# A change to a kernel

A Trainium2 kernel in raw Bass. Each change is traced through the code before it is run; then its result is given, and at the end why.

## The inputs

From the reference program:

~~~python
D_MODEL = 1024
BATCH = 1
SEQ = 256
DEPTH = 2
HEAD_DIM = 64
ATTN_SCALE = HEAD_DIM ** -0.5
ROPE_THETA = 10000.0
Q_BLOCK = 128
NEG_INF = -1e30
NORM_EPS = 1e-6
A_HEADS = D_MODEL // (4 * HEAD_DIM)
A_KV_HEADS = max(1, A_HEADS // 2)
A_WINDOW = 128
B_HEADS = D_MODEL // (4 * HEAD_DIM)
B_KV_HEADS = 1
CMP_STRIDE = 16
CMP_LEN = 2 * CMP_STRIDE
CMP_HIDDEN = 4 * HEAD_DIM
SLC_LEN = 64
SLC_TOPK = 16
NSA_WINDOW = 512
SLC_FORCED_SCORE = 1e9
C_HEAD_DIM = 128
C_HEADS = D_MODEL // (2 * C_HEAD_DIM)
CONV_WIDTH = 4
GDN_CHUNK = 64
D_FF_RAW = -(-8 * D_MODEL // 3)
D_FF = -(-D_FF_RAW // 256) * 256
A_Q = A_HEADS * HEAD_DIM
A_KV = A_KV_HEADS * HEAD_DIM
B_Q = B_HEADS * HEAD_DIM
B_KV = B_KV_HEADS * HEAD_DIM
B_GATES = 3 * B_HEADS
C_QK = C_HEADS * C_HEAD_DIM
MIX_WIDTH = A_Q + B_Q + C_QK
IN_SPLITS = (A_Q, A_KV, A_KV, B_Q, B_KV, B_KV, B_KV, B_KV, B_KV, B_KV, B_GATES, 3 * C_QK, C_QK, C_HEADS, C_HEADS)
IN_WIDTH = sum(IN_SPLITS)
N_HEADS = 16
A_HEADS_2 = 8
def setup_inputs(seed=0):
    out = dict(first_inputs(seed))
    for name, value in second_inputs(seed + 1).items():
        if name != "x":
            out[name + "_2"] = value
    return out
def setup_inputs(seed=0):
    import zlib
    import numpy as np
    out = dict(_drawn_inputs(seed))
    spreads = {}
    factors = {'attn_sinks': 5.828,
     'cmp_pe_k': 8.0,
     'cmp_pe_v': 3.861,
     'idx_k_norm_2': 3.211,
     'ffn_norm_2': 2.752,
     'conv_b_2': 2.769,
     'final_norm_2': 2.835}
    for name, (base, spread) in spreads.items():
        noise = np.random.default_rng([zlib.crc32(name.encode()), seed]).standard_normal(out[name].shape)
        drawn = base * np.exp(spread * noise) if base else spread * noise
        out[name] = jnp.asarray(drawn.astype(out[name].dtype))
    for name, factor in factors.items():
        out[name] = (out[name] * factor).astype(out[name].dtype)
    return out
~~~

## The kernel

This version passes the check below. Parts that the changes do not touch are left out, as marked.

~~~python
import concourse.bass as bass
from concourse import mybir
from contextlib import ExitStack
F32 = mybir.dt.float32
ALU = mybir.AluOpType
ACT = mybir.ActivationFunctionType
AX = mybir.AxisListType
P = 128
S = 256
QT = S // P
D = 1024
KT = D // P
HD = 64
NG = 4
L1 = 2
# ... lines 16 to 21 stand in the diff
NEG = -1e30
N_CMP = S // 16 - 1
CMP_PAIRS = 16
# ... lines 25 to 33 stand in the diff
V1W = 668
V2 = dict(norm_attn=(0, 8), norm_ffn=(8, 8), conv_w=(16, 132), conv_b=(148, 44))
V2W = 192
CN = dict(cos=(0, 256), sin=(256, 256), ident=(512, 128), rot=(640, 128), ones=(768, 128), halves=(896, 128),
          upper=(1024, 128), strict=(1152, 128), levels=(1280, 896), causal0=(2176, 128), band1=(2304, 256),
          causal1=(2560, 256), cmp_mask=(2816, 30), cmp_valid=(2846, 30), final1=(2876, 8), final2=(2884, 8),
          knorm=(2892, 1), eps=(2893, 1))
CNW = 2894
class Chain:
    def __init__(self, eng, sem):
        self.eng, self.sem, self.n = eng, sem, 0
    def mark(self, ins):
        self.n += 1
        ins.then_inc(self.sem, 1)
# ... lines 48 to 52 left out
def hybrid_then_mixture(nc, xT, c, vec1, vec2, consts, dist, table, ada, w_mix, w_tok, w_cmp, w_out, w_gu, w_dn,
                        even_in, even_tail, odd_in, w_o2, w_up2, w_dn2, y, bias_dram,
                        bias_wide):
    phases = {}
    count = dict(chunk=0, event=0, tile=0)
    chunk_end = []
    def phase(name, chunks, events, tiles):
        phases[name] = dict(n0=count["chunk"], e0=count["event"], t0=count["tile"], chunks=chunks)
        for ev in events:
            count["event"] += ev
            chunk_end.append(count["event"])
# ... lines 64 to 73 stand in the diff
    phase("even", 8, [4, 4, 2, 4, 4, 2, 4, 4], 28)
    phase("tail", 1, [3], 3)
    phase("o0", 2, [4] * 2, 8)
# ... lines 77 to 86 left out
    with ctx:
        def sb(name, shape):
            return ctx.enter_context(nc.sbuf_tensor(name, shape, F32))
        def sem(name):
            return ctx.enter_context(nc.semaphore(name))
        ring = sb("ring", [P, SLOTS, KT * CH])
# ... lines 93 to 95 left out
        v1 = sb("v1", [P, L1, V1W])
        v2 = sb("v2", [P, 2, V2W])
        cn = sb("cn", [P, CNW])
# ... lines 99 to 120 stand in the diff
                size *= n
            flat = arena[:, at:at + size]
# ... lines 123 to 140 left out
        knT = view(8704, NCH, GD)
# ... lines 142 to 149 left out
        U = view(10240, NCH, GD)
# ... lines 151 to 157 left out
        raw = view(21056, 8, S)
        dist_sb = view(21056, 2, BIAS_W)[0:33]
        tab_rows = view(21824, 2, BIAS_W)[0:16]
        rot = view(11264, 7, S)
        xpe = view(16384, 2, CMP_PAIRS * N_CMP).rearrange("p a (k n) -> p a k n", k=CMP_PAIRS)
# ... lines 163 to 172 left out
        bank = ctx.enter_context(nc.psum_tensor("bank", [P, 8, 512], F32))
        def vec(l, name):
            at, n = V1[name]
            return v1[:, l, at:at + n]
        def vec_b(l, name):
            at, n = V2[name]
            return v2[:, l, at:at + n]
        def const(name):
            at, n = CN[name]
            return cn[:, at:at + n]
        ident = const("ident")
        upper = const("upper")
        def over(ap, n):
            return ap.rearrange("p (a m) -> p a m", a=1).to_broadcast([ap.shape[0], n, ap.shape[1]])
# ... lines 187 to 197 stand in the diff
        hn_ready = sem("hn_ready")
        h_ready = sem("h_ready")
# ... lines 200 to 203 left out
        xpe_ready = sem("xpe_ready")
# ... lines 205 to 213 left out
        probs_ready = sem("probs_ready")
        trans_ready = sem("trans_ready")
        pt_ready = sem("pt_ready")
        pv_done = sem("pv_done")
        o_evac = sem("o_evac")
# ... lines 219 to 258 left out
        dve_chain = sem("dve_chain")
        act_chain = sem("act_chain")
        pool_chain = sem("pool_chain")
        units = []
# ... lines 263 to 266 left out
        LO, HI = slice(0, HD), slice(HD, P)
# ... lines 268 to 322 left out
        def evacs_before(u):
            return sum(units[i]["end"] for i in range(u))
        def key_tiles(u):
            w = units[u]["w"]
            return [(kt, min(P, w - kt * P)) for kt in range((w + P - 1) // P)]
# ... lines 328 to 336 stand in the diff
                sp.dma_start(ring[:, n % SLOTS, 0:size], src).then_inc(slot_in[n % SLOTS], 16)
            def load_phase(name, src, per_chunk, size):
                ph = phases[name]
                n0, e0, chunks = ph["n0"], ph["e0"], ph["chunks"]
                turns = (chunks - SLOTS) // SLOTS if per_chunk else 0
                for j in range(min(SLOTS, chunks)):
                    load(n0 + j, src[j], size)
                if turns > 1:
                    with sp.Fori(0, turns) as i:
                        for j in range(SLOTS):
                            sp.wait_ge(gemm_ready, i * (SLOTS * per_chunk) + e0 + per_chunk * (j + 1))
                            sp.dma_start(ring[:, (n0 + j) % SLOTS, 0:size].rearrange("p (a n) -> p a n", a=1),
                                         src[bass.ds(i * SLOTS + SLOTS + j, 1)].rearrange("a p n -> p a n"))\
                                .then_inc(slot_in[(n0 + j) % SLOTS], 16)
                    done = SLOTS * (turns + 1)
                else:
                    done = min(SLOTS, chunks)
                for j in range(done, chunks):
# ... lines 355 to 364 stand in the diff
                    sp.dma_start(bias_wide, bass.AP(tensor=bias_dram.tensor, offset=0,
                                                    ap=[[BIAS_W, 32], [0, P], [1, BIAS_W]])).then_inc(wide_out, 16)
                load_phase(f"gu{l}", w_gu[l], 4, full)
                load_phase(f"dn{l}", w_dn[l], 1, FT * P)
            sp.wait_ge(wide_out, 16)
            sp.wait_ge(gemm_freed, phases["gu1"]["t0"])
            for a in range(2):
                skewed = bass.AP(tensor=bias_wide.tensor, offset=a * 16 * P * BIAS_W + P - 1,
                                 ap=[[BIAS_W - 1, P], [P * BIAS_W, 16], [1, S]])
                sp.dma_start(bias2[:, a, :, :], skewed).then_inc(bias_in, 16)
# ... lines 375 to 387 left out
        def _(pe):
            def chunk_in(n):
                pe.wait_ge(slot_in[n % SLOTS], 16 * (n // SLOTS + 1))
# ... lines 391 to 396 left out
            def weights(n, cols):
                return ring[:, n % SLOTS, 0:KT * cols].rearrange("p (k n) -> p k n", k=KT)
            def channel_tile(out, w, col, src):
                for k in range(KT):
                    last = nc.tensor.matmul(out, w[:, k, col:col + P], src[:, k, :], start=(k == 0), stop=(k == KT - 1))
                last.then_inc(gemm_ready, 1)
            def token_tile(out, w, lo, hi, src, qt):
# ... lines 404 to 406 left out
                last.then_inc(gemm_ready, 1)
            def norm_sums(n):
                for k in range(KT):
                    if k % 2 == 0:
                        pe.wait_ge(sq_ready, 4 * n + k // 2 + 1)
# ... lines 412 to 431 stand in the diff
                    U = units[u]
                    if u >= 2:
                        pe.wait_ge(logits_done, u - 1)
                    for s in range(NG):
                        last = nc.tensor.matmul(bank[:, 2 * (u % 2) + s // 2, (s % 2) * S:(s % 2) * S + U["w"]],
                                                U["q"][s], U["k"][s], start=True, stop=True)
                    last.then_inc(scores_ready, 1)
                def transposes(u):
                    pe.wait_ge(probs_ready, u + 1)
                    if u >= 1:
                        pe.wait_ge(pt_ready, u)
# ... lines 443 to 449 stand in the diff
                    pe.wait_ge(pt_ready, u + 1)
                    if U["start"] and evacs_before(u):
                        pe.wait_ge(o_evac, evacs_before(u))
                    tiles = key_tiles(u)
                    for lo, hi, v in U["pv"]:
                        for kt, n in tiles:
                            last = nc.tensor.matmul(
# ... lines 457 to 468 stand in the diff
                u_end = stages[f"hybrid{l}"][1]
                def group(j, srcs, done):
                    if j >= 4:
                        pe.wait_ge(gt_copied, done)
                    for i, src in enumerate(srcs):
                        last = nc.tensor.transpose(bank[:, j % 4, i * P:i * P + P], src, ident)
                    last.then_inc(gt_ready, 1)
                pe.wait_ge(silu_ready, 3 * (l + 1))
# ... lines 477 to 489 stand in the diff
                    + [[qn[:, 4 * cc + i, :] for i in range(4)] for cc in range(2)] + [[qd[:, i, :] for i in range(4)]]
# ... lines 491 to 499 stand in the diff
                for lv in range(LEVELS):
                    pe.wait_ge(mb_ready, l * LEVELS + lv + 1)
                    for half in range(2):
                        if lv:
                            pe.wait_ge(x_upd, l * 2 * LEVELS + 2 * (lv - 1) + half + 1)
                        for i in range(4):
                            ch = 4 * half + i
# ... lines 507 to 512 stand in the diff
                            ch = 4 * half + i
                            if lv < LEVELS - 1:
# ... lines 515 to 539 left out
                for i in range(GH):
                    nc.tensor.matmul(bank[:, 6, i * P:i * P + P], qdT[:, i, :], st[:, i, :], start=True, stop=False)
# ... lines 542 to 547 stand in the diff
            def projection(name, src, tiles_from):
                ph = phases[name]
# ... lines 550 to 553 left out
                    channel_tile(bank[:, j % 4, 0:S], weights(ph["n0"] + j // 4, CH), (j % 4) * P, src)
            def up(name):
                ph = phases[name]
                n0, t0 = ph["n0"], ph["t0"]
                def one(j, arrived, free):
                    w = weights(n0 + j, CH)
                    pe.wait_ge(slot_in[(n0 + j) % SLOTS], arrived)
# ... lines 561 to 564 left out
                pe.wait_ge(gemm_freed, t0)
# ... lines 566 to 570 left out
            def down(name):
                ph = phases[name]
                n0, t0 = ph["n0"], ph["t0"]
                for j in range(KT):
                    chunk_in(n0 + j)
                    tile_free(name, j)
                    w = ring[:, (n0 + j) % SLOTS, 0:FT * P].rearrange("p (k n) -> p k n", k=FT)
                    for k in range(FT):
# ... lines 579 to 591 stand in the diff
                for j in range(22):
                    if j < 20:
# ... lines 594 to 598 left out
                        channel_tile(bank[:, j % 4, 0:S], weights(ph["n0"] + j // 4, CH), (j % 4) * P, h)
                        if j >= 8 and j < 14:
                            t = j - 8
                            pe.wait_ge(gemm_freed, ph["t0"] + t + 1)
# ... lines 603 to 610 left out
                        token_tile(bank[:, j % 4, :], weights(ph["n0"] + 5, CH), 0, CH, h, j - 20)
# ... lines 612 to 614 left out
                    token_tile(bank[:, (22 + qt) % 4, 0:TOKW], weights(phases[f"tok{l}"]["n0"], TOKW), 0, TOKW, h, qt)
# ... lines 616 to 705 left out
        def _(act):
            ch = Chain(act, act_chain)
            def norm_squares(n):
                for j in range(4):
                    if norm_input[n]:
                        act.wait_ge(gemm_freed, phases[norm_input[n]]["t0"] + 2 * j + 2)
# ... lines 712 to 718 left out
            def norm_shift(n, l, part):
# ... lines 720 to 726 stand in the diff
                nc.scalar.activation(dst, src, func).then_inc(gemm_freed, 1)
# ... lines 728 to 740 stand in the diff
                    if u >= 2:
                        act.wait_ge(pv_done, u - 1)
                    for kt, m in key_tiles(u):
# ... lines 744 to 752 stand in the diff
                def group(j, dst):
# ... lines 754 to 760 left out
                nc.scalar.activation(small[:, 88:92], vec(l, "a_log"), ACT.Exp).then_inc(g_fun, 1)
                act.wait_ge(g_arg, 5 * l + 2)
                nc.scalar.activation(small[:, 64:64 + NCH], small[:, 64:64 + NCH], ACT.Ln).then_inc(g_fun, 1)
                act.wait_ge(g_arg, 5 * l + 3)
                nc.scalar.activation(small[:, 128:144], small[:, 128:144], ACT.Sqrt, bias=const("eps")).then_inc(g_fun, 1)
# ... lines 766 to 796 left out
                nc.scalar.activation(small[:, 152:160], small[:, 144:152], ACT.Sqrt, bias=const("eps"), scale=1.0 / GD)\
# ... lines 798 to 805 stand in the diff
            act.wait_ge(tab_copied, 2)
            act.dma_start(bias_dram.rearrange("a h d -> h a d"), tab_rows[:, :, :]).then_inc(tab_out, 16)
            n = 0
            for l in range(L1):
# ... lines 810 to 813 left out
                e0 = phases[f"in{l}"]["e0"]
# ... lines 815 to 854 left out
            for l, name in enumerate(("even", "odd")):
# ... lines 856 to 894 left out
                with act.Fori(0, 11) as i:
# ... lines 896 to 903 left out
                    for b in range(2):
                        act.wait_ge(gemm_freed, i * 4 + ph["t0"] + 2 * b + 2)
# ... lines 906 to 909 left out
        def _(dve):
            V = nc.vector
            ch = Chain(dve, dve_chain)
            def normalise(n, scale, out, sig):
                dve.wait_ge(std_ready, n + 1)
                ch(V.reciprocal(rstd[:, :], std[:, :]))
                for k in range(KT):
                    V.scalar_tensor_tensor(out=out[:, k, :], in0=x[:, k, :], scalar=scale[:, k:k + 1], in1=rstd[:, :],
                                           op0=ALU.mult, op1=ALU.mult).then_inc(sig, 1)
# ... lines 919 to 929 stand in the diff
                        ch(V.tensor_tensor(out, out, U["sel"], ALU.add))
                    red = V.tensor_reduce(out=negm[:, b, :], in_=out, op=ALU.max, axis=AX.X, negate=True)
                    if U["sink"] is not None:
                        ch(red)
                        ch(V.scalar_tensor_tensor(out=negm[:, b, :], in0=U["sink"], scalar=-1.0, in1=negm[:, b, :],
                                                  op0=ALU.mult, op1=ALU.min))
# ... lines 936 to 945 stand in the diff
                    if U["gate"] is not None:
# ... lines 947 to 949 left out
                def evac(u):
                    U = units[u]
# ... lines 952 to 954 left out
                    for s, rows, tile in U["evac"]:
# ... lines 956 to 964 stand in the diff
                        evac(u - 1)
            def delta_net(l):
                a = small[:, 64:64 + NCH]
                relu = small[:, 72:72 + NCH]
                ea, g, gc = small[:, 88:92], small[:, 96:96 + NCH], small[:, 104:104 + NCH]
# ... lines 970 to 976 left out
                V.tensor_copy(a, small[:, 80:88]).then_inc(g_arg, 1)
# ... lines 978 to 980 left out
                V.tensor_scalar(a, a, 1.0, None, ALU.add).then_inc(g_arg, 1)
# ... lines 982 to 986 left out
                V.tensor_copy(gB, along(g, P)).then_inc(g_ready, 1)
                dve.wait_ge(gt_copied, 15 * l + 4)
                for qk in range(2):
                    ch(V.tensor_tensor(sq_tok, tok[:, qk], tok[:, qk], ALU.mult))
                    last = V.tensor_reduce(out=rqk[:, NCH * qk:NCH * qk + NCH], in_=sq_tok, op=ALU.add, axis=AX.X)
# ... lines 992 to 998 stand in the diff
                for cc in range(2):
# ... lines 1000 to 1017 left out
                ch.mark(V.tensor_tensor(kd, kn[:, 0:GH], along(ekd[:, 0:GH], GD), ALU.mult))
                V.tensor_tensor(qd, qn[:, GH:NCH], along(eg[:, GH:NCH], GD), ALU.mult).then_inc(scaled, 1)
# ... lines 1020 to 1026 stand in the diff
                V.tensor_tensor(MT, MT, over(const("strict"), NCH), ALU.mult).then_inc(mt_ready, 1)
                for lv in range(LEVELS):
                    for half in range(2):
                        hs = slice(4 * half, 4 * half + 4)
                        if lv == 0:
                            dve.wait_ge(mb_ready, l * LEVELS + 1)
                            dve.wait_ge(t1_ready, l * 2 * LEVELS + half + 1)
                            ps = bank[:, half, :].rearrange("p (a n) -> p a n", a=4)
                            V.tensor_tensor(X[:, hs], over(ident, 4), ps, ALU.subtract)
                            V.tensor_tensor(XT[:, hs], over(ident, 4), MbT[:, 0, hs], ALU.subtract).then_inc(x_upd, 1)
                        else:
                            dve.wait_ge(dx_ready, l * 2 * (LEVELS - 1) + 2 * (lv - 1) + half + 1)
                            if lv < LEVELS - 1:
                                ps = bank[:, 2 + half, :].rearrange("p (a n) -> p a n", a=4)
                                V.tensor_tensor(X[:, hs], X[:, hs], ps, ALU.subtract)
                            ps = bank[:, 4 + half, :].rearrange("p (a n) -> p a n", a=4)
# ... lines 1043 to 1051 left out
                for cc in range(2):
                    cs = slice(GH * cc, GH * cc + GH)
                    ps = bank[:, 4 + 2 * cc, :].rearrange("p (a n) -> p a n", a=4)
# ... lines 1055 to 1057 left out
                V.tensor_tensor(o_n, o_n, z.rearrange("p c (h n) -> p (c h) n", h=GH), ALU.mult).then_inc(on_ready, 1)
            def residual(name, gate):
                ph = phases[name]
                for k in range(KT):
                    dve.wait_ge(gemm_ready, ph["e0"] + k + 1)
                    ps = bank[:, k % 4, 0:S]
                    if gate is None:
                        ins = V.tensor_tensor(x[:, k, :], x[:, k, :], ps, ALU.add)
                    else:
# ... lines 1067 to 1085 stand in the diff
                    dve.wait_ge(rot_ready, 6 * l + t + 1)
                    ch.mark(V.tensor_tensor(tmp[:, 0, :], raw[:, t, :], const("cos"), ALU.mult))
                    ch(V.tensor_tensor(tmp[:, 1, :], bank[:, 4 + t % 2, 0:S], const("sin"), ALU.mult))
                    V.tensor_tensor(rot[:, t, :], tmp[:, 0, :], tmp[:, 1, :], ALU.add).then_inc(rope_done, 1)
# ... lines 1090 to 1095 stand in the diff
                    for tap in range(4):
                        if tap:
                            ch.wait()
                        for t in range(4 * part, 4 * part + 4):
                            src, wt = conv_in[:, t, tap:tap + S], cw[:, tap, t:t + 1]
                            if tap == 0:
                                ins = V.tensor_scalar(conv[:, t, :], src, wt, None, ALU.mult)
                            else:
                                ins = V.scalar_tensor_tensor(out=conv[:, t, :], in0=src, scalar=wt, in1=conv[:, t, :],
                                                             op0=ALU.mult, op1=ALU.add)
                            if tap == 3 and t % 4 == 3:
# ... lines 1107 to 1127 stand in the diff
                        dve.wait_ge(sg_ready, i * 2 + FT * l + b + 1)
                        dve.wait_ge(gemm_ready, i * 4 + ph["e0"] + 2 * b + 2)
                        V.tensor_tensor(act_T[:, bass.ds(i * 2 + b, 1), :],
# ... lines 1131 to 1137 stand in the diff
            for l, name in enumerate(("even", "odd")):
                normalise(n, vec_b(l, "norm_attn"), h, h_ready)
                if l == 0:
                    dve.wait_ge(ki_std, 1)
                    ch(V.reciprocal(rstd[:, :], std[:, :]))
                    V.scalar_tensor_tensor(out=qk2[:, 24, :], in0=qk2[:, 24, :], scalar=const("knorm"), in1=rstd[:, :],
                                           op0=ALU.mult, op1=ALU.mult).then_inc(ki_ready, 1)
                    ch(V.tensor_scalar(wi, wi, 16 ** -0.5, None, ALU.mult))
                    for i in range(QT * 4):
                        qt, g, w = i // 4, i % 4, P * (i // 4 + 1)
                        dve.wait_ge(ix_relu, i + 1)
                        for s in range(NG):
                            col = wi[:, qt, NG * g + s:NG * g + s + 1]
                            src = rel[:, i % 2, s, 0:w]
                            if g == 0 and s == 0:
                                ins = V.tensor_scalar(score[:, qt, 0:w], src, col, None, ALU.mult)
                            else:
                                ins = V.scalar_tensor_tensor(out=score[:, qt, 0:w], in0=src, scalar=col,
# ... lines 1156 to 1174 left out
                with dve.Fori(0, 11) as i:
# ... lines 1176 to 1188 left out
                    for b in range(2):
                        dve.wait_ge(sg_ready, i * 2 + FT * (L1 + l) + b + 1)
                        dve.wait_ge(gemm_freed, i * 4 + ph["t0"] + 2 * b + 2)
# ... lines 1192 to 1199 left out
        def _(pool):
            ch = Chain(pool, pool_chain)
            G = nc.gpsimd
# ... lines 1203 to 1209 stand in the diff
                    if U.get("valid") is not None:
                        ch(ins)
                        ins = G.tensor_tensor(out, out, U["valid"], ALU.mult)
                    ins.then_inc(probs_ready, 1)
            for l in range(L1):
                attention(f"hybrid{l}")
                pool.wait_ge(mt_ready, l + 1)
                for lv in range(LEVELS):
# ... lines 1218 to 1220 left out
                    G.tensor_tensor(MbT[:, lv % 2], MT, over(lm, NCH), ALU.mult).then_inc(mb_ready, 1)
# ... lines 1222 to 1254 left out
    dist = np.zeros((33, 2, BIAS_W), f)
    seen = d >= 0
    for a in range(2):
        dist[bucket[seen], a, np.nonzero(seen)[0]] = 1.0
    dist[32, 0] = np.where(seen, 0.0, NEG)
    times = ((d <= 128) * 1 + (d % 4 == 0) + (d % 16 == 0)) * seen
    dist[32, 1] = np.where(times > 0, np.log(np.maximum(times, 1)), NEG)
    return parts, dist
def kernel(**inputs):
# ... lines 1264 to 1272 left out
    def chunks(w, width):
        return np.stack([pack(w[:, c:c + width]) for c in range(0, w.shape[1], width)])
    def pairs(w):
        lo, hi = w[:, :DFF].reshape(-1, FT, P), w[:, DFF:].reshape(-1, FT, P)
        return np.stack([lo, hi], axis=2).reshape(w.shape[0], 2 * DFF)
    def wide(v):
        return np.broadcast_to(v[None, :], (P, v.size))
    w_mix, w_tok, vec1 = [], [], []
# ... lines 1281 to 1295 left out
    vec2 = []
# ... lines 1297 to 1301 left out
    parts, dist = shape_constants()
    knorm = a["idx_k_norm_2"][0]
    parts.update(final1=cols(a["final_norm"]), final2=cols(a["final_norm_2"]),
                 knorm=np.concatenate([knorm, knorm])[:, None])
    consts = np.concatenate([np.asarray(parts[n], np.float32) for n in CN], axis=1)
    table = np.concatenate([a["rel_bias_2"].reshape(32, 4, 4)[:, :, slots].reshape(32, 16), np.ones((1, 16), np.float32)])
    even = a["w_in_even_2"][0]
    wi = even[:, 4160:4176].reshape(D, 4, 4)[:, :, slots].reshape(D, 16)
    ki = even[:, 4096:4160]
# ... lines 1311 to 1317 stand in the diff
        w_dn=np.stack([chunks(a["w_down"][l], P) for l in range(L1)]),
        even_in=chunks(even[:, 0:4096], CH), even_tail=pack(np.concatenate([ki, ki, wi], axis=1)),
# ... lines 1320 to 1332 left out
~~~

## The check

Each version is built for the chip and then run in the instruction-level simulator with its race detector on. The run must end, and the outputs must be finite and agree with the reference within bounds. A version can fail by a data race, a semaphore race, a deadlock, NaN or inf, wrong values, a read of memory that it has not written, or a refusal by the build. The simulator fills memory that was never written with NaN and refuses most reads of bytes that still belong to an earlier tile.

## Change 1, to the kernel above

~~~diff
--- before.py
+++ after.py
@@ -16,6 +16,9 @@
 DFF = 2816
 FT = DFF // P
 CH = 512
+ADA_L = 6 * D // CH
+ADA = L1 * ADA_L
+ADA_FIRST = 2 * D // CH
 SLOTS = 3
 EPS = 1e-6
 SCALE = HD ** -0.5
@@ -25,9 +28,12 @@
 GH = 4
 GD = 128
 NCH = QT * GH
+DEPTH = 3
 LEVELS = 7
 TOKW = 276
 GATES, A_COL, B_COL = 256, 268, 272
+KQ_BANKS = (4, 5, 6, 3)
+MOD_COL = 256
 BIAS_W = 384
 V1 = dict(norm_mix=(0, 8), norm_ffn=(8, 8), ada_b=(16, 48), conv=(64, 48), gnorm=(112, 128), sink=(240, 4),
           a_log=(244, 4), dt=(248, 4), pe_k=(252, 16), pe_v=(268, 16), w2k=(284, 256), w2v=(540, 128))
@@ -64,10 +70,13 @@
         count["chunk"] += chunks
         count["tile"] += tiles
     for l in range(L1):
-        phase(f"ada{l}", 12, [1] * 12, 0)
+        if l == 0:
+            phase("ada_first", ADA_FIRST, [1] * ADA_FIRST, 0)
         phase(f"in{l}", 6, [4] * 5 + [2], 22)
         phase(f"tok{l}", 1, [2], 2)
         phase(f"cmp{l}", 2, [1] * 2, 0)
+        if l == 0:
+            phase("ada_rest", ADA - ADA_FIRST, [1] * (ADA - ADA_FIRST), 0)
         phase(f"out{l}", 2, [4] * 2, 8)
         phase(f"gu{l}", 11, [4] * 11, 44)
         phase(f"dn{l}", 8, [1] * 8, 8)
@@ -99,22 +108,22 @@
         c_in = sb("c_in", [P, KT])
         c_silu = sb("c_silu", [P, KT])
         table_sb = sb("table_sb", [33, 16])
-        mod = sb("mod", [P, 48])
-        gain = sb("gain", [P, 2, KT])
+        mod = sb("mod", [P, L1, 48])
+        gain = sb("gain", [P, L1, 2, KT])
         std = sb("std", [P, S])
         rstd = sb("rstd", [P, S])
         sg = sb("sg", [P, 2, S])
-        small = sb("small", [P, 640])
-        lg = sb("lg", [P, 2, NG, S])
+        small = sb("small", [P, 176])
+        lg = sb("lg", [P, DEPTH, NG, S])
         pT = sb("pT", [P, 2, QT, NG * P])
-        negm = sb("negm", [P, 2, NG])
-        sums = sb("sums", [P, 2, NG])
-        esink = sb("esink", [P, 2, NG])
-        rec = sb("rec", [P, 2, NG])
+        negm = sb("negm", [P, DEPTH, NG])
+        sums = sb("sums", [P, DEPTH, NG])
+        esink = sb("esink", [P, DEPTH, NG])
+        rec = sb("rec", [P, DEPTH, NG])
         kcT = sb("kcT", [P, N_CMP])
         vc = sb("vc", [N_CMP, HD])
         hid = sb("hid", [P, 2, 2, N_CMP])
-        arena = sb("arena", [P, 24064])
+        arena = sb("arena", [P, 23104])
         def view(at, *shape):
             size = 1
             for n in shape:
@@ -187,11 +196,13 @@
         def along(ap, n):
             return ap.rearrange("p (m a) -> p m a", a=1).to_broadcast([ap.shape[0], ap.shape[1], n])
         consts_in = sem("consts_in")
+        c_loaded = sem("c_loaded")
         slot_in = [sem(f"slot_in{s}") for s in range(SLOTS)]
         gemm_ready = sem("gemm_ready")
         gemm_freed = sem("gemm_freed")
         c_ready = sem("c_ready")
         x_ready = sem("x_ready")
+        mod_read = sem("mod_read")
         sq_ready = sem("sq_ready")
         ssq_ready = sem("ssq_ready")
         std_ready = sem("std_ready")
@@ -328,9 +339,7 @@
         block = ctx.enter_context(nc.Block())
         @block.sync
         def _(sp):
-            for dst, src in ((c_in[:, :], c), (cn[:, :], consts), (x[:, :, :], xT), (v1[:, :, :], vec1),
-                             (v2[:, :, :], vec2), (dist_sb[:, :, :], dist), (table_sb[:, :], table)):
-                sp.dma_start(dst, src).then_inc(consts_in, 16)
+            sp.dma_start(c_in[:, :], c).then_inc(c_loaded, 16)
             def load(n, src, size):
                 if n >= SLOTS:
                     sp.wait_ge(gemm_ready, chunk_end[n - SLOTS])
@@ -355,10 +364,19 @@
                     load(n0 + j, src[j], size)
             full = KT * CH
             for l in range(L1):
-                load_phase(f"ada{l}", ada[l], 1, full)
+                if l == 0:
+                    for j in range(SLOTS):
+                        load(j, ada[j], full)
+                    for dst, src in ((cn[:, :], consts), (x[:, :, :], xT), (v1[:, :, :], vec1),
+                                     (v2[:, :, :], vec2), (dist_sb[:, :, :], dist), (table_sb[:, :], table)):
+                        sp.dma_start(dst, src).then_inc(consts_in, 16)
+                    for j in range(SLOTS, ADA_FIRST):
+                        load(j, ada[j], full)
                 load_phase(f"in{l}", w_mix[l], 0, full)
                 load(phases[f"tok{l}"]["n0"], w_tok[l], KT * TOKW)
                 load_phase(f"cmp{l}", w_cmp[l], 0, full)
+                if l == 0:
+                    load_phase("ada_rest", ada[ADA_FIRST:ADA], 1, full)
                 load_phase(f"out{l}", w_out[l], 0, full)
                 if l == 0:
                     sp.wait_ge(tab_out, 16)
@@ -412,20 +430,20 @@
                     last = nc.tensor.matmul(bank[:, 7, 0:S], const("ones"), h[:, k, :],
                                             start=(k == 0), stop=(k == KT - 1))
                 last.then_inc(ssq_ready, 1)
-            def modulation(l):
-                ph = phases[f"ada{l}"]
-                pe.wait_ge(c_ready, 1)
-                with pe.Fori(0, 12 // SLOTS) as i:
-                    for j in range(SLOTS):
-                        slot = (ph["n0"] + j) % SLOTS
-                        pe.wait_ge(slot_in[slot], i * 16 + 16 * ((ph["n0"] + j) // SLOTS + 1))
-                        w = ring[:, slot, :].rearrange("p (k n) -> p k n", k=KT)
-                        for m in range(4):
-                            for k in range(KT):
-                                last = nc.tensor.matmul(bank[:, 6, bass.ds(i * 12 + 4 * j + m, 1)],
-                                                        w[:, k, m * P:m * P + P], c_silu[:, k:k + 1],
-                                                        start=(k == 0), stop=(k == KT - 1))
-                        last.then_inc(gemm_ready, 1)
+            def modulation(m):
+                nn = phases["ada_first"]["n0"] + m if m < ADA_FIRST else phases["ada_rest"]["n0"] + m - ADA_FIRST
+                chunk_in(nn)
+                w = weights(nn, CH)
+                for t in range(4):
+                    at = MOD_COL + 4 * m + t
+                    for k in range(KT):
+                        last = nc.tensor.matmul(bank[:, 7, at:at + 1], w[:, k, t * P:t * P + P], c_silu[:, k:k + 1],
+                                                start=(k == 0), stop=(k == KT - 1))
+                last.then_inc(gemm_ready, 1)
+            waiting = list(range(ADA_FIRST, ADA))
+            def fill(count):
+                for _ in range(min(count, len(waiting))):
+                    modulation(waiting.pop(0))
             def attention(name):
                 u0, u1 = stages[name]
                 def scores(u):
@@ -443,7 +461,7 @@
                     for kt, n in key_tiles(u):
                         for s in range(NG):
                             last = nc.tensor.transpose(bank[0:n, 4 + kt, s * P:s * P + P],
-                                                       lg[:, u % 2, s, kt * P:kt * P + n], ident)
+                                                       lg[:, u % DEPTH, s, kt * P:kt * P + n], ident)
                     last.then_inc(trans_ready, 1)
                 def values(u):
                     U = units[u]
@@ -457,12 +475,13 @@
                                 bank[0:HD, 6, lo * P:hi * P], v(kt), pT[0:n, u % 2, kt, lo * P:hi * P],
                                 start=U["start"] and kt == 0, stop=U["end"] and kt == tiles[-1][0])
                     last.then_inc(pv_done, 1)
-                scores(u0)
-                scores(u0 + 1)
+                for u in range(u0, u0 + DEPTH):
+                    scores(u)
                 for u in range(u0, u1):
+                    fill(1)
                     transposes(u)
-                    if u + 2 < u1:
-                        scores(u + 2)
+                    if u + DEPTH < u1:
+                        scores(u + DEPTH)
                     values(u)
             def delta_net(l):
                 g0 = 15 * l
@@ -477,13 +496,16 @@
                 pe.wait_ge(logits_done, u_end)
                 for j in range(6):
                     group(j, [conv[:, 4 * (j // 2) + hd, (j % 2) * P:(j % 2) * P + P] for hd in range(GH)], g0 + j - 3)
+                fill(1)
                 pe.wait_ge(g_ready, l + 1)
                 pe.wait_ge(pt_ready, u_end)
-                nc.tensor.matmul(bank[:, 7, 0:NCH], upper, small[:, 96:96 + NCH], start=True, stop=True)
+                pe.wait_ge(o_evac, evacs_before(u_end))
+                nc.tensor.matmul(bank[:, 6, 0:NCH], upper, small[:, 96:96 + NCH], start=True, stop=True)
                 for ch in range(NCH):
                     last = nc.tensor.matmul(bank[:, 4 + ch // 4, (ch % 4) * P:(ch % 4) * P + P], gB[:, ch, :], upper,
                                             start=True, stop=True)
                 last.then_inc(gc_ready, 1)
+                fill(2)
                 pe.wait_ge(scaled, l + 1)
                 lists = [[kb[:, 4 * cc + i, :] for i in range(4)] for cc in range(2)] \
                     + [[kn[:, 4 * cc + i, :] for i in range(4)] for cc in range(2)] \
@@ -491,9 +513,8 @@
                 for j, srcs in enumerate(lists):
                     group(6 + j, srcs, g0 + 6 + j - 3)
                 pe.wait_ge(gt_copied, g0 + 13)
-                pe.wait_ge(o_evac, evacs_before(u_end))
                 for ch in range(NCH):
-                    last = nc.tensor.matmul(bank[:, 4 + ch // 2, (ch % 2) * S:(ch % 2) * S + S], knT[:, ch, :],
+                    last = nc.tensor.matmul(bank[:, KQ_BANKS[ch // 2], (ch % 2) * S:(ch % 2) * S + S], knT[:, ch, :],
                                             kbqT[:, ch, :, :].rearrange("p a n -> p (a n)"), start=True, stop=True)
                     if ch % 2:
                         last.then_inc(kq_ready, 1)
@@ -507,6 +528,7 @@
                             last = nc.tensor.matmul(bank[:, half, i * P:i * P + P], MbT[:, lv % 2, ch, :],
                                                     X[:, ch, :] if lv else ident, start=True, stop=True)
                         last.then_inc(t1_ready, 1)
+                    fill(1)
                     for half in range(2 if lv else 0):
                         pe.wait_ge(t1_copied, l * 2 * (LEVELS - 1) + 2 * (lv - 1) + half + 1)
                         for i in range(4):
@@ -542,6 +564,7 @@
                     last = nc.tensor.matmul(bank[:, 6, i * P:i * P + P], QKT[:, GH + i, :], U[:, GH + i, :],
                                             start=False, stop=True)
                 last.then_inc(o_ready, 1)
+                fill(len(waiting))
                 pe.wait_ge(on_ready, l + 1)
                 for cc in range(2):
                     group(13 + cc, [o_n[:, GH * cc + i, :] for i in range(GH)], g0 + 13)
@@ -579,13 +602,17 @@
                         last = nc.tensor.matmul(bank[:, j % 4, 0:S], w[:, k, :], act_T[:, k, :],
                                                 start=(k == 0), stop=(k == FT - 1))
                     last.then_inc(gemm_ready, 1)
-            pe.wait_ge(consts_in, 16 * 7)
+            pe.wait_ge(c_ready, 1)
+            for m in range(ADA_FIRST):
+                modulation(m)
+            pe.wait_ge(consts_in, 16 * 6)
             for a in range(2):
                 last = nc.tensor.matmul(bank[0:16, a, 0:BIAS_W], table_sb[:, :], dist_sb[:, a, :], start=True, stop=True)
             last.then_inc(tab_ready, 1)
             n = 0
             for l in range(L1):
-                modulation(l)
+                if l == 0:
+                    pe.wait_ge(mod_read, 1)
                 norm_sums(n)
                 pe.wait_ge(tab_copied, 2)
                 ph = phases[f"in{l}"]
@@ -720,7 +747,7 @@
                 for k in range(KT):
                     act.wait_ge(hn_ready, KT * n + k + 1)
                     col = 24 * part + k
-                    nc.scalar.activation(h[:, k, :], h[:, k, :], ACT.Identity, bias=mod[:, col:col + 1])\
+                    nc.scalar.activation(h[:, k, :], h[:, k, :], ACT.Identity, bias=mod[:, l, col:col + 1])\
                         .then_inc(h_ready, 1)
             def take(e, dst, src, func=ACT.Copy):
                 act.wait_ge(gemm_ready, e + 1)
@@ -728,13 +755,13 @@
             def attention(name):
                 u0, u1 = stages[name]
                 def exps(u):
-                    U = units[u]
+                    U, b = units[u], u % DEPTH
                     act.wait_ge(logits_done, u + 1)
                     for s in range(NG):
-                        last = nc.scalar.activation(lg[:, u % 2, s, 0:U["w"]], lg[:, u % 2, s, 0:U["w"]], ACT.Exp,
-                                                    bias=negm[:, u % 2, s:s + 1], accum_out=sums[:, u % 2, s:s + 1])
+                        last = nc.scalar.activation(lg[:, b, s, 0:U["w"]], lg[:, b, s, 0:U["w"]], ACT.Exp,
+                                                    bias=negm[:, b, s:s + 1], accum_out=sums[:, b, s:s + 1])
                     if U["sink"] is not None:
-                        last = nc.scalar.activation(esink[:, u % 2, :], esink[:, u % 2, :], ACT.Exp)
+                        last = nc.scalar.activation(esink[:, b, :], esink[:, b, :], ACT.Exp)
                     last.then_inc(exps_done, 1)
                 def copy_pt(u):
                     act.wait_ge(trans_ready, u + 1)
@@ -744,9 +771,10 @@
                         last = nc.scalar.activation(pT[0:m, u % 2, kt, :], bank[0:m, 4 + kt, :], ACT.Copy)
                     last.then_inc(pt_ready, 1)
                 exps(u0)
+                exps(u0 + 1)
                 for u in range(u0, u1):
-                    if u + 1 < u1:
-                        exps(u + 1)
+                    if u + 2 < u1:
+                        exps(u + 2)
                     copy_pt(u)
             def delta_net(l):
                 g0 = 15 * l
@@ -798,8 +826,9 @@
                     .then_inc(g_fun, 1)
                 for cc in range(2):
                     group(13 + cc, mix[:, 4:8, cc * P:cc * P + P])
-            act.wait_ge(consts_in, 16 * 7)
+            act.wait_ge(c_loaded, 16)
             nc.scalar.activation(c_silu[:, :], c_in[:, :], ACT.Silu).then_inc(c_ready, 1)
+            act.wait_ge(consts_in, 16 * 6)
             act.wait_ge(tab_ready, 1)
             for a in range(2):
                 nc.scalar.activation(tab_rows[:, a, :], bank[0:16, a, 0:BIAS_W], ACT.Copy).then_inc(tab_copied, 1)
@@ -919,11 +948,11 @@
             def attention(name):
                 u0, u1 = stages[name]
                 def logits(u):
-                    U, b, w = units[u], u % 2, units[u]["w"]
+                    U, b, w = units[u], u % DEPTH, units[u]["w"]
                     dve.wait_ge(scores_ready, u + 1)
-                    if u >= 2:
-                        dve.wait_ge(trans_ready, u - 1)
-                    s_ps = bank[:, 2 * b:2 * b + 2, :].rearrange("p b (s n) -> p (b s) n", s=2)[:, :, 0:w]
+                    if u >= DEPTH:
+                        dve.wait_ge(trans_ready, u - DEPTH + 1)
+                    s_ps = bank[:, 2 * (u % 2):2 * (u % 2) + 2, :].rearrange("p b (s n) -> p (b s) n", s=2)[:, :, 0:w]
                     out = lg[:, b, :, 0:w]
                     ch(V.scalar_tensor_tensor(out=out, in0=s_ps, scalar=SCALE, in1=U["bias"], op0=ALU.mult, op1=ALU.add))
                     if U.get("sel") is not None:
@@ -936,10 +965,8 @@
                         red = V.tensor_tensor(esink[:, b, :], U["sink"], negm[:, b, :], ALU.add)
                     red.then_inc(logits_done, 1)
                 def recip(u):
-                    U, b = units[u], u % 2
+                    U, b = units[u], u % DEPTH
                     dve.wait_ge(exps_done, u + 1)
-                    if u >= 2:
-                        dve.wait_ge(probs_ready, u - 1)
                     if U["sink"] is not None:
                         ch(V.tensor_tensor(sums[:, b, :], sums[:, b, :], esink[:, b, :], ALU.add))
                     r = V.reciprocal(rec[:, b, :], sums[:, b, :])
@@ -956,9 +983,10 @@
                         last = V.tensor_copy(mix[rows, tile, U["qs"]], bank[0:HD, 6, s * P:s * P + P])
                     last.then_inc(o_evac, 1)
                 logits(u0)
+                logits(u0 + 1)
                 for u in range(u0, u1 + 1):
-                    if u + 1 < u1:
-                        logits(u + 1)
+                    if u + 2 < u1:
+                        logits(u + 2)
                     if u < u1:
                         recip(u)
                     if u > u0:
@@ -992,7 +1020,7 @@
                     ch(last)
                 V.tensor_copy(rqk, rqk).then_inc(g_arg, 1)
                 dve.wait_ge(gc_ready, l + 1)
-                ch(V.tensor_copy(gc, bank[:, 7, 0:NCH]))
+                ch(V.tensor_copy(gc, bank[:, 6, 0:NCH]))
                 for i in range(NCH):
                     ch.mark(V.tensor_scalar(Dm[:, i, :], bank[:, 4 + i // 4, (i % 4) * P:(i % 4) * P + P],
                                             gc[:, i:i + 1], 0.0, ALU.subtract, ALU.min))
@@ -1020,7 +1048,7 @@
                 ch.wait()
                 for b in range(4):
                     dve.wait_ge(kq_ready, 4 * l + b + 1)
-                    ps = bank[:, 4 + b, :].rearrange("p (i a n) -> p i a n", i=2, a=2)
+                    ps = bank[:, KQ_BANKS[b], :].rearrange("p (i a n) -> p i a n", i=2, a=2)
                     ch.mark(V.tensor_tensor(MT[:, 2 * b:2 * b + 2], ps[:, :, 0, :], Dm[:, 2 * b:2 * b + 2], ALU.mult))
                     ch.mark(V.tensor_tensor(QKT[:, 2 * b:2 * b + 2], ps[:, :, 1, :], Dm[:, 2 * b:2 * b + 2], ALU.mult))
                 ch.wait()
@@ -1067,19 +1095,28 @@
                         ins = V.scalar_tensor_tensor(out=x[:, k, :], in0=ps, scalar=gate[:, k:k + 1], in1=x[:, k, :],
                                                      op0=ALU.mult, op1=ALU.add)
                     ins.then_inc(gemm_freed, 1)
-            dve.wait_ge(consts_in, 16 * 7)
+            def modulation(l, m0, m1):
+                last = ADA_L * l + m1
+                dve.wait_ge(gemm_ready, phases["ada_rest"]["e0"] + last - ADA_FIRST if last > ADA_FIRST else last)
+                at = MOD_COL + 4 * ADA_L * l
+                ch(V.tensor_tensor(mod[:, l, 4 * m0:4 * m1], bank[:, 7, at + 4 * m0:at + 4 * m1],
+                                   vec(l, "ada_b")[:, 4 * m0:4 * m1], ALU.add))
+            def norm_gain(l, part):
+                return V.scalar_tensor_tensor(out=gain[:, l, part, :], in0=mod[:, l, 24 * part + 8:24 * part + 16],
+                                              scalar=1.0, in1=vec(l, ("norm_mix", "norm_ffn")[part]),
+                                              op0=ALU.add, op1=ALU.mult)
             V.memset(conv_in[:, :, 0:3], 0.0).then_inc(act_ready, 1)
             dve.wait_ge(act_ready, 1)
             n = 0
             for l in range(L1):
                 if l:
                     ch(V.memset(conv_in[:, :, 0:3], 0.0))
-                dve.wait_ge(gemm_ready, phases[f"ada{l}"]["e0"] + 12)
-                ch(V.tensor_tensor(mod[:, :], bank[:, 6, 0:48], vec(l, "ada_b"), ALU.add))
-                for part, name in enumerate(("norm_mix", "norm_ffn")):
-                    ch(V.scalar_tensor_tensor(out=gain[:, part, :], in0=mod[:, 24 * part + 8:24 * part + 16], scalar=1.0,
-                                              in1=vec(l, name), op0=ALU.add, op1=ALU.mult))
-                normalise(n, gain[:, 0, :], h, hn_ready)
+                if l == 0:
+                    dve.wait_ge(consts_in, 16 * 6)
+                    modulation(0, 0, ADA_FIRST)
+                    norm_gain(0, 0).then_inc(mod_read, 1)
+                    dve.wait_ge(mod_read, 1)
+                normalise(n, gain[:, l, 0, :], h, hn_ready)
                 t0 = phases[f"in{l}"]["t0"]
                 for t in range(6):
                     dve.wait_ge(gemm_freed, t0 + t + 1)
@@ -1090,6 +1127,15 @@
                     dve.wait_ge(rope_done, 7 * l + t + 1)
                 V.tensor_copy(rot[LO, 6, :], rot[HI, 5, :])
                 V.tensor_copy(rot[HI, 6, :], rot[LO, 5, :]).then_inc(rope_done, 1)
+                dve.wait_ge(gemm_freed, t0 + 8)
+                for kv, pe_name in enumerate(("pe_k", "pe_v")):
+                    for two, rows in enumerate((LO, HI)):
+                        base = raw[rows, 6 + kv, :].rearrange("p (n q a) -> p a q n", q=8, a=2)[:, two]
+                        for hf in range(2):
+                            last = V.tensor_tensor(
+                                xpe[rows, kv, 8 * hf:8 * hf + 8, :], base[:, :, hf:hf + N_CMP],
+                                along(vec(l, pe_name)[rows, 8 * hf:8 * hf + 8], N_CMP), ALU.add)
+                    last.then_inc(xpe_ready, 1)
                 cw = vec(l, "conv").rearrange("p (j t) -> p j t", j=4)
                 for part in range(3):
                     dve.wait_ge(gemm_freed, t0 + 8 + 4 * part + 4)
@@ -1107,21 +1153,19 @@
                                 ins.then_inc(conv_ready, 1)
                             else:
                                 ch.mark(ins)
-                for kv, pe_name in enumerate(("pe_k", "pe_v")):
-                    for two, rows in enumerate((LO, HI)):
-                        base = raw[rows, 6 + kv, :].rearrange("p (n q a) -> p a q n", q=8, a=2)[:, two]
-                        for hf in range(2):
-                            last = V.tensor_tensor(
-                                xpe[rows, kv, 8 * hf:8 * hf + 8, :], base[:, :, hf:hf + N_CMP],
-                                along(vec(l, pe_name)[rows, 8 * hf:8 * hf + 8], N_CMP), ALU.add)
-                    last.then_inc(xpe_ready, 1)
                 dve.wait_ge(gate_exp, l + 1)
                 ch(V.tensor_scalar(small[:, 0:32], small[:, 0:32], 1.0, None, ALU.add))
                 ch(V.reciprocal(small[:, 0:32], small[:, 0:32]))
                 attention(f"hybrid{l}")
                 delta_net(l)
-                residual(f"out{l}", mod[:, 16:24])
-                normalise(n + 1, gain[:, 1, :], h, hn_ready)
+                if l == 0:
+                    modulation(0, ADA_FIRST, ADA_L)
+                    modulation(1, 0, ADA_L)
+                    ch.mark(norm_gain(0, 1))
+                    ch.mark(norm_gain(1, 0))
+                    ch(norm_gain(1, 1))
+                residual(f"out{l}", mod[:, l, 16:24])
+                normalise(n + 1, gain[:, l, 1, :], h, hn_ready)
                 ph = phases[f"gu{l}"]
                 with dve.Fori(0, 11) as i:
                     for b in range(2):
@@ -1131,7 +1175,7 @@
                                         sg[:, b, :].rearrange("p (a n) -> p a n", a=1),
                                         bank[:, 2 * b + 1, 0:S].rearrange("p (a n) -> p a n", a=1), ALU.mult)\
                             .then_inc(gemm_freed, 2)
-                residual(f"dn{l}", mod[:, 40:48])
+                residual(f"dn{l}", mod[:, l, 40:48])
                 n += 2
             normalise(n, const("final1"), x, x_ready)
             n += 1
@@ -1203,7 +1247,7 @@
             def attention(name):
                 u0, u1 = stages[name]
                 for u in range(u0, u1):
-                    U, b, w = units[u], u % 2, units[u]["w"]
+                    U, b, w = units[u], u % DEPTH, units[u]["w"]
                     pool.wait_ge(rec_ready, u + 1)
                     out = lg[:, b, :, 0:w]
                     ins = G.tensor_tensor(out, out, along(rec[:, b, :], w), ALU.mult)
@@ -1311,7 +1355,7 @@
     arrays = dict(
         xT=a["x"][0].T.reshape(KT, P, S).transpose(1, 0, 2), c=cols(a["c"][0]),
         vec1=np.stack(vec1, axis=1), vec2=np.stack(vec2, axis=1), consts=consts, dist=dist, table=table,
-        ada=np.stack([chunks(a["ada_w"][l], CH) for l in range(L1)]), w_mix=np.stack(w_mix), w_tok=np.stack(w_tok),
+        ada=np.concatenate([chunks(a["ada_w"][l], CH) for l in range(L1)]), w_mix=np.stack(w_mix), w_tok=np.stack(w_tok),
         w_cmp=np.stack([np.stack([pack(a[n][l]) for n in ("cmp_k_w1", "cmp_v_w1")]) for l in range(L1)]),
         w_out=np.stack([chunks(a["w_out"][l], CH) for l in range(L1)]),
         w_gu=np.stack([chunks(pairs(a["w_gate_up"][l]), CH) for l in range(L1)]),
~~~

### Trace

1. Hunks in order.
- Constants: ADA_L = 12, ADA = 24, ADA_FIRST = 4, DEPTH = 3, KQ_BANKS = (4,5,6,3), MOD_COL = 256.
- Phases: `ada{l}` becomes `ada_first` (4 chunks) and `ada_rest` (20 chunks, after `cmp0`).
- Buffers: `mod`, `gain` gain a layer axis; `lg`, `negm`, `sums`, `esink`, `rec` get 3 slots; `small` 640→176; `arena` 24064→23104.
- New semaphores `c_loaded`, `mod_read`.
- SP: `c_in` alone first; six constants after three ada loads; `ada_rest` load.
- PE: `modulation(m)` writes bank 7, columns 256+4m+t; `fill`; attention lookahead 3; gc matmul moves to bank 6, `o_evac` wait moves up; KQ banks; `fill` calls; `mod_read` wait.
- ACT: `mod[:, l]`, `u % DEPTH`, exps lookahead 2, split waits.
- DVE: logits and recip slots, `probs_ready` wait removed, lookahead 2, banks, `modulation`/`norm_gain`, `consts_in` wait moved, `xpe` block moved before conv.
- Pool: slot `u % DEPTH`. Host: `ada` concatenated to 24 chunks.

2. Chunk numbers. `ada_first` n 0–3, events 1–4; `in0` n 4–9, e0 4; `tok0` n 10; `cmp0` 11–12; `ada_rest` n0 = 13, e0 = 4+22+2+2 = 30. `load_phase`: turns = 17//3 = 5. Loads 13–15 wait events 28, 29, 30. Fori trip i=0, j=0 waits 31 (chunk 13 done) and loads chunk 16 into slot 1; i=4, j=2 waits 45 (chunk 27), loading chunk 30. done = 18; chunks 31, 32 wait 46, 47. Source index reaches 19 of 20. `chunk_in(13)` waits `slot_in[1]` ≥ 80, five loads. PE consumes m = 4..23 in order, `fill(len(waiting))` before `out0`. The counts agree.

3. Bank 7. Columns reach 256+92+3 = 351. Each column's group of eight matmuls is contiguous; `start` clears bits, not data (the Trainium skill, PSUM — Partial Sum Buffer). Does DVE read bank 7 while PE writes it? First read: columns 256–271 after `gemm_ready` ≥ 4; `norm_sums(0)` waits `mod_read`, raised by `norm_gain(0,0)` behind the chained read. Second reads: `modulation(0,4,12)` waits 30+8 = 38, reading 272–303, while PE modulations 12..23 might still write. These follow DVE `delta_net(0)`. DVE signals `on_ready` last, and PE `fill(len(waiting))` stands after `o_ready` but is not awaited by DVE. Fill count before it: one per attention unit, 1+2, and 7 levels. With ten or more units in `hybrid0` all 20 precede `o_ready`, which orders them. The unit list is left out. `modulation(1,0,12)` waits 50, all fills. The next writer, `norm_sums(1)`, needs squares gated by `gemm_freed` from `residual`, after the chained reads. ACT's read of norm 0 from bank 7 precedes `h`, hence every fill. Step 3 stays open only on an unseen count.

4. Constants ordering. ACT waits `c_loaded` 16, then `consts_in` 96; six DMAs give 96. PE modulation needs only `c_silu` and the ring. DVE's wait now stands after `V.memset(conv_in[:, :, 0:3], 0.0)`. Does `conv_in` overlap `dist_sb` (arena 21056–21823, DMA-written)? The `conv_in` declaration is left out. In layer 1 the memset repeats, which suggests an arena alias, but `raw` at 21056 with 8·256 ends at 23104, so it is the top view among the printed ones and is live alongside `conv_in`. No printed line places `conv_in` there.

5. Sizes. `raw` ends exactly at 23104; `tab_rows` ends at 22592. `small` is indexed to 160 in printed lines; others are left out. Growth: `lg` +4096 B, `mod` +192, `gain` +64, stats +64; shrink: `small` −1856, `arena` −3840. Net −1280 B per partition.

6. PE attention order with u0 = 0: scores 0, 1, 2; scores(2) writes banks 0–1 after `logits_done` ≥ 1. Loop u: fill, transposes(u), scores(u+3) waiting `logits_done` ≥ u+2, values(u). DVE: logits 0, 1; then logits(u+2), recip(u), evac(u−1). logits(u+2) needs scores(u+2), issued in PE trip u−1, and `trans_ready` ≥ u, same trip. PE trip u−1 needs probs(u−1) from recip(u−1), DVE trip u−1; scores(u+2) needs logits(u), earlier. transposes(u−1) needs copy_pt(u−2): ACT trip u−2 first runs exps(u), needing logits(u), done. values(u−2) may need evac up to u−3, DVE trip u−2. evac(u−1) needs values(u−1), needing copy_pt(u−1) after exps(u+1): done. For u0 > 0, logits(u0), logits(u0+1) need transposes of the earlier stage only. No cycle forms.

7. Removed `probs_ready` wait in recip(u), writing `rec[:, u%3]`, read by Pool unit u−3. logits(u+2) before it waits `trans_ready` ≥ u, so transposes(u−1) finished after `probs_ready` ≥ u. For the last two trips, u1−2 and u1−1, the latest wait is logits(u1−1): `trans_ready` ≥ u1−3, so probs up to unit u1−4 are done; recip(u1−1) overwrites unit u1−4's slot. Covered exactly. `sums` slot: exps(u) overwrites after logits(u), whose `trans_ready` wait follows transposes(u−3), Pool(u−3) and recip(u−3). `negm`, `esink` follow that chain through exps(u−3).

8. gc in bank 6. The write at columns 0–7 follows the moved `o_evac` wait; the Dm matmuls use banks 4, 5. DVE reads after `gc_ready`. KQ writes banks 4, 5, 6, 3 after `gt_copied` ≥ g0+13: six conv groups plus seven list groups give 13, so group 11's bank 3 and every other are copied. The list groups wait `scaled`, raised after DVE's gc copy, which `ch` completes. Later bank 3 use: DVE reads `2 + half` at lv ≥ 1, whose matmuls follow `mb_ready`, after `mt_ready`, after the KQ reads' `ch.wait()`. Ordered.

9. Moved `xpe`. It reads `raw[:, 6]`, `raw[:, 7]` after `gemm_freed` ≥ t0+8, the eighth tile; the old position relied on the conv wait t0+12. It writes arena 16384–17343. Could that alias `conv`, written next on DVE, or `conv_in`, written by ACT? In the old order both `conv` and `xpe` were live together, since PE read `conv` in `delta_net` later, so `conv` is disjoint. An alias with `conv_in` would matter now; that view is left out. Its operands start on the same partitions, `rows`.

10. `mod`, `gain` reads. `norm_shift(0, part 0)` reads columns 0–7 of 0–15. Gates 16:24, 40:48 and `gain[0,1]`, `gain[1,*]` are written before `residual("out0")`, closed by `ch(norm_gain(1, 1))`. Column start for layer 1 is 256+48 = 304, matching m = 12. `norm_gain(0,0)` is read after DVE's own `mod_read` wait.

11. Weighing. No printed line shows a certain fault. The riskiest new access is DVE's bank 7 read in `modulation(0, ADA_FIRST, ADA_L)` against late fills, closed by `o_ready` when the fills are exhausted before it; next come the early memset and the `xpe` alias, resting on views left out. The forecast is a pass, with a data race the main alternative.

Verdict before the run: it passes the check (chance of passing: 62 in 100).

### Result

The version failed with a data race.

~~~text
PsumBankConflict: PSUM bank conflict (core 0): DVE READ(bank) and the earlier PE WRITE(bank) both use PSUM bank 7, partitions 0-31, and nothing orders them: the earlier instruction is PE instruction #1343 and engine DVE is only synchronized with PE instructions through #1315.
Prior Instruction I-1993 :  PE Matmult out=[dt.float32@bank_set+3931:[[4096, 128], [1, 1]]] in=[dt.float32@c_silu_set+3:[[8, 128], [1, 1]], dt.float32@ring_set+6016:[[12288, 128], [1, 128]]] start_tensor_calc=False stop_tensor_calc=False tile_size=(128, 128) tile_position=(0, 0) 
Current Instruction I-7124 : DVE TensorTensor wait:S[gemm_ready]>=38 out=[dt.float32@mod_set+16:[[96, 128], [1, 32]]] in=[dt.float32@bank_set+3856:[[4096, 128], [1, 32]], dt.float32@v1_set+32:[[1336, 128], [1, 32]]] op=AluOpType.add  update:S[dve_chain]++1
~~~

## Trying a fix

Step 3 left this open on the unit count. Source offset 3856 is bank 7, column 272, behind `gemm_ready` ≥ 38; PE writes column 347, m = 22. PE #1316 opens m = 22, so ten fills plus eight units left two. The read must follow event 50, which `modulation(1, 0, ADA_L)` awaits.

~~~diff
--- before.py
+++ after.py
@@ -1160,6 +1160,6 @@
                 delta_net(l)
                 if l == 0:
+                    modulation(1, 0, ADA_L)
                     modulation(0, ADA_FIRST, ADA_L)
-                    modulation(1, 0, ADA_L)
                     ch.mark(norm_gain(0, 1))
                     ch.mark(norm_gain(1, 0))
~~~

The first read of the pair now waits for 30 + 20 = 50, the last `ada_rest` event, so no fill can still write bank 7, and the second read inherits that order. PE issues every fill before `out0` and waits for nothing from these reads, so no cycle forms; `norm_sums(1)` comes only after `residual`. No space or count changes. What remains is a later fault that the stop hid, in layer 1 or in left-out users of bank 7's upper columns. Chance of passing: 85 in 100.

The patched version passed the check.

The run confirms that event 50 orders both late bank 7 reads; the patched version was not run on a chip. It cures the fault. The m = 4 to 11 read now comes after every fill; an overlap with later fills of the same bank and quadrants was the fault itself. Its own wait for 38 is now redundant. The eight units rest on a guess: the unit list is left out, and #1315 is only likely the `o_ready` matmul. Other hunks are not proven singly.

## Why change 1 failed

The deciding rule is in the Trainium skill, PSUM — Partial Sum Buffer: two engines on one bank × quadrant collide even on disjoint columns. Before the change, DVE waited for all twelve chunks of the layer, `["e0"] + 12`, before it read them, and no later matmul of `modulation` could be in flight.

On a chip (not run) an overlap would raise `PSUM_COLLISION` and could put wrong values into `mod`.

The trace in hindsight. Step 3 reached the right pair, then left it: "Step 3 stays open only on an unseen count." Step 11 turned that into a pass: "closed by `o_ready` when the fills are exhausted before it". The assumption of ten or more units in `hybrid0` was never tested. The unit list is left out, but the printed text pointed the other way: 38 is below 50, no printed wait covers `fill(len(waiting))` before the read, and QT = 2 times one A branch plus three B branches (`B_GATES = 3 * B_HEADS`) likely gives 8. Step 9 miscounted `xpe`: the view holds 2 · 16 · 15 = 480 elements, so it covers arena 16384–16863, not 16384–17343; this has no bearing on the failure. The early `memset` and the moved `xpe` block also stand in the patched version, which shows only that the simulator accepted them.

To carry over. When matmuls are spread as filler into a PSUM bank that another engine reads in parts, check that every filler write to that bank in the 32-partition quadrants that the reader touches is ordered against the read, not only the writes to the columns it reads: either the reader's wait covers the write, or the write waits for the read. Count the filler slots against the work, and treat a leftover flush issued after the last awaited increment as unordered unless the flush itself waits for the read.
